# A change to a kernel

A Trainium2 kernel in raw Bass. Each change is traced through the code before it is run; then its result is given, and at the end why.

## The inputs

From the reference program:

~~~python
D_MODEL = 2048
BATCH = 1
SEQ = 256
DEPTH = 1
DEC_BATCH = 1
DEC_SEQ = 32
PAST_LEN = 128
CHUNK = 64
HEAD_DIM = 64
H_A = 12
KV_A = 4
H_IDX = 8
D_IDX = 64
TOPK_MAX = 256
H_B = 10
KV_B = 2
WINDOW = 128
B_PREV = WINDOW // CHUNK
H_C = 10
C_PREV = 8
C_REACH = C_PREV * CHUNK
C_MAX_REL = 256
D_MIX = (H_A + H_B + H_C) * HEAD_DIM
D_FF = 5504
N_BUCKETS = 32
T5_MAX_DIST = 1024
EPS = 1e-6
NEG = -1e30
ATTN_SCALE = HEAD_DIM ** -0.5
IDX_SCALE = (H_IDX * D_IDX) ** -0.5
SPLIT_WIDTHS = (H_A * HEAD_DIM, KV_A * HEAD_DIM, KV_A * HEAD_DIM, H_IDX * D_IDX, D_IDX, H_IDX,
                H_B * HEAD_DIM, KV_B * HEAD_DIM, KV_B * HEAD_DIM,
                H_C * HEAD_DIM, H_C * HEAD_DIM, H_C * HEAD_DIM)
D_IN = sum(SPLIT_WIDTHS)
kernel_name = 'hybrid_streaming_encoder_step'
_drawn_inputs = setup_inputs
def setup_inputs(seed: int = 0) -> dict:
    key = jax.random.key(seed)
    ks = jax.random.split(key, 20)
    nrm = lambda k, shape, s: jax.random.normal(k, shape, jnp.float32) * s
    n_b = min(WINDOW, PAST_LEN)
    n_c = min(C_REACH, PAST_LEN)
    return {
        'x_prompt': nrm(ks[0], (BATCH, SEQ, D_MODEL), 1.0),
        'x_sample': nrm(ks[1], (DEC_BATCH, DEC_SEQ, D_MODEL), 1.0),
        'cache_a_k': nrm(ks[2], (DEPTH, DEC_BATCH, PAST_LEN, KV_A, HEAD_DIM), 1.0),
        'cache_a_v': nrm(ks[3], (DEPTH, DEC_BATCH, PAST_LEN, KV_A, HEAD_DIM), 1.0),
        'cache_a_kidx': nrm(ks[4], (DEPTH, DEC_BATCH, PAST_LEN, D_IDX), 1.0),
        'cache_b_k': nrm(ks[5], (DEPTH, DEC_BATCH, n_b, KV_B, HEAD_DIM), 1.0),
        'cache_b_v': nrm(ks[6], (DEPTH, DEC_BATCH, n_b, KV_B, HEAD_DIM), 1.0),
        'cache_c_k': nrm(ks[7], (DEPTH, DEC_BATCH, n_c, H_C, HEAD_DIM), 1.0),
        'cache_c_v': nrm(ks[8], (DEPTH, DEC_BATCH, n_c, H_C, HEAD_DIM), 1.0),
        'w_in': nrm(ks[9], (DEPTH, D_MODEL, D_IN), D_MODEL ** -0.5),
        'w_out': nrm(ks[10], (DEPTH, D_MIX, D_MODEL), D_MIX ** -0.5),
        'qk_norm': 1.0 + nrm(ks[11], (DEPTH, 6, HEAD_DIM), 0.01),
        'sinks': nrm(ks[12], (DEPTH, H_B), 0.5),
        'c_rel_bias': nrm(ks[13], (DEPTH, 2 * C_MAX_REL + 1, H_C), 0.1),
        't5_rel_bias': nrm(ks[14], (N_BUCKETS, H_A + H_B), 0.1),
        'norm_gains': 1.0 + nrm(ks[15], (DEPTH, 3, D_MODEL), 0.01),
        'w_ffn_gate': nrm(ks[16], (DEPTH, 2, D_MODEL, D_FF), D_MODEL ** -0.5),
        'w_ffn_up': nrm(ks[17], (DEPTH, 2, D_MODEL, D_FF), D_MODEL ** -0.5),
        'w_ffn_down': nrm(ks[18], (DEPTH, 2, D_FF, D_MODEL), D_FF ** -0.5),
    }
def setup_inputs(seed=0):
    import zlib
    import numpy as np
    out = dict(_drawn_inputs(seed))
    spreads = {}
    factors = {'qk_norm': 5.254, 'sinks': 8.0, 'c_rel_bias': 7.729, 't5_rel_bias': 4.903}
    for name, (base, spread) in spreads.items():
        noise = np.random.default_rng([zlib.crc32(name.encode()), seed]).standard_normal(out[name].shape)
        drawn = base * np.exp(spread * noise) if base else spread * noise
        out[name] = __import__('jax').numpy.asarray(drawn.astype(out[name].dtype))
    for name, factor in factors.items():
        out[name] = (out[name] * factor).astype(out[name].dtype)
    return out
~~~

## The kernel

This version passes the check below. Parts that the changes do not touch are left out, as marked.

~~~python
from contextlib import ExitStack
import numpy as np
import concourse.bass as bass
from concourse import mybir
ALU = mybir.AluOpType
ACT = mybir.ActivationFunctionType
AX_X = mybir.AxisListType.X
F32 = mybir.dt.float32
F32R = mybir.dt.float32r
P = 128
HD = 64
CHUNK = 64
H_A, KV_A, H_IDX, H_B, KV_B, H_C = 12, 4, 8, 10, 2, 10
# ... lines 14 to 17 left out
ATTN_SCALE = HD ** -0.5
IDX_SCALE = (H_IDX * HD) ** -0.5
# ... lines 20 to 30 left out
def in_columns():
    widths = (H_A, KV_A, KV_A, H_IDX, 1, H_IDX / HD, H_B, KV_B, KV_B, H_C, H_C, H_C)
    starts = [0]
    for w in widths:
        starts.append(starts[-1] + int(w * HD))
# ... lines 36 to 38 left out
    def heads(a, b):
        return np.concatenate([np.arange(a, a + HD), np.arange(b, b + HD)])
    strips = [whole(qi + i * P) for i in range(4)] + [whole(ki)] + [whole(ka + i * P) for i in range(4)] + [whole(kb), whole(vb)]
    for i in range(5):
        strips += [whole(kc + i * P), whole(qc + i * P), heads(qb + i * HD, qb + (5 + i) * HD), whole(vc + i * P)]
    for i in range(3):
        strips += [heads(qa + (s * 6 + i) * HD, qa + (s * 6 + 3 + i) * HD) for s in range(2)]
    return np.concatenate(strips)
def out_rows():
# ... lines 48 to 50 left out
    return np.concatenate([np.arange(h * HD, (h + 1) * HD) for pair in pairs for h in pair])
# ... lines 52 to 81 left out
def encoder_step(nc, x, cak, cav, caki, cbk, cbv, cck, ccv, w_in, w_out, qk_norm, sinks, c_bias, t5_bias,
                 gains, w_gate, w_up, w_down, onehot,
                 yt, pak, pav, paki, pbk, pbv, pck, pcv, sak, sav, saki, sbk, sbv, sck, scv):
    T_P, T_S = pav.shape[2], sav.shape[2]
# ... lines 86 to 88 left out
    NT = T_P + T_S
    DT, FT = D // P, D_FF // P
    assert T_P == 2 * P and T_S == 32 and PAST == P and w_out.shape[1:] == (16, P)
    assert cbv.shape[2] == P and ccv.shape[2] == P
    C_ROW = c_bias.shape[1]
    K_P, K_S = T_P // 4, (PAST + T_S) // 4
# ... lines 95 to 97 left out
    with ctx:
        def sb(name, shape, dt=F32, scope=ctx):
            return scope.enter_context(nc.sbuf_tensor(name, shape, dt))
        def sem(name):
            return ctx.enter_context(nc.semaphore(name))
# ... lines 103 to 106 left out
        w_hi = [sb(f"w_hi{s}", [P, 16, P], F32R) for s in range(2)]
# ... lines 108 to 111 left out
        with ExitStack() as ffn_scope:
            gu_hi = sb("gu_hi", [P, thirds[0], NT], F32R, ffn_scope)
# ... lines 114 to 116 left out
        ident = sb("ident", [P, P])
        mean_d = sb("mean_d", [P, P])
        mean_hd = sb("mean_hd", [P, P])
        mean_hd2 = sb("mean_hd2", [P, 2])
# ... lines 121 to 130 left out
        warm = gu_hi[:, 0:2, :].rearrange("p k n -> p (k n)")[:, 0:512]
        KEYS = T_P + PAST + T_S
        kt_a = sb("kt_a", [P, 2, KEYS])
        kt_b = sb("kt_b", [P, KEYS])
        kt_i = sb("kt_i", [P, KEYS])
        kc_cache = sb("kc_cache", [P, 5, P])
        v_a = sb("v_a", [P, 4, 2 * P])
        v_b = sb("v_b", [P, 4, P])
        with ExitStack() as scope:
            x_sq = sb("x_sq", [P, DT, NT], F32, scope)
        with ExitStack() as scope:
            g_act = sb("g_act", [P, NT], F32, scope)
            g_sig = sb("g_sig", [P, NT], F32, scope)
            u_act = sb("u_act", [P, NT], F32, scope)
            gu = sb("gu", [P, NT], F32, scope)
            y_t = [sb(f"y_t{s}", [P, NT], F32, scope) for s in range(2)]
# ... lines 147 to 157 stand in the diff
        v_c = sb("v_c", [P, 4, P])
        kt_c = sb("kt_c", [P, KEYS])
        vec_t5 = sb("vec_t5", [H_A + H_B, VEC])
        with ExitStack() as scope:
            t5_rows = sb("t5_rows", [T5_BUCKETS, H_A + H_B], F32, scope)
            hot = sb("hot", [T5_BUCKETS, VEC], F32, scope)
        s_buf = [sb(f"s_buf{s}", [P, 2, T_P]) for s in range(2)]
        s_buf += [z_prep[:, 0:2, 0:T_P], z_prep[:, 2:4, 0:T_P]]
        p_t = [sb(f"p_t{r}", [P, 4, P]) for r in range(3)]
        bias_rev = [sb(f"bias_rev{s}", [P, 2, T_P]) for s in range(2)]
        idx_acc = [sb(f"idx_acc{r}", [P, n]) for r, n in enumerate((2 * P, P, PAST + T_S))]
        a_mask = [sb(f"a_mask{r}", [P, n]) for r, n in enumerate((2 * P, P, PAST + T_S))]
# ... lines 170 to 177 left out
        psum = [ctx.enter_context(nc.psum_tensor(f"bank{b}", [P, 512], F32)) for b in range(8)]
        bank_w = psum[0:2]
        bank_s = psum[2:4]
        bank_t = psum[4:6]
        bank_o = psum[6]
        bank_m = psum[7]
# ... lines 184 to 191 left out
        part_used = sem("wo_strip_half_multiplied")
        x_in = [sem(f"x_loaded{c}") for c in range(4)]
        gains_in = sem("gains_loaded")
        small_in = sem("small_inputs_loaded")
        cache_in = sem("key_caches_loaded")
# ... lines 197 to 202 stand in the diff
        first_in = [[sem(f"first_strip{s}_quarter{q}_loaded") for q in range(4)] for s in range(2)]
        first_hi = sem("first_pair_quarter_hi_ready")
        first_lo = sem("first_pair_quarter_lo_ready")
        second_in = [sem("second_pair_strip_loaded0"), sem("second_pair_strip_loaded1")]
        warm_rdy = sem("warm_tile_set")
# ... lines 208 to 217 left out
        m_done = sem("misc_bank_written")
# ... lines 219 to 254 left out
        pe_passed = sem("narrow_product_begins")
        pool_passed = sem("pool_passed_wait")
        dve_link = sem("vector_step")
        block = ctx.enter_context(nc.Block())
        QUARTERS = [slice(4 * q, 4 * q + 4) for q in range(4)]
# ... lines 260 to 269 stand in the diff
        def buf(ph, s):
            return (ph.n0 + s) % 2
        def raw_tile(ph, j, s):
            n = strip_no(ph, j, s)
            return raw_second[s] if isinstance(n, int) and n in (2, 3) else raw[buf(ph, s)]
# ... lines 275 to 280 left out
        def half_tiles(ph, half):
            return (slice(0, 8), slice(8, ph.tiles))[half ^ (ph.name == "wo")]
# ... lines 283 to 311 left out
        misc_no, norm_no, kout_no, vout_no = {}, {}, {}, {}
        at = 1 + 1
        for step in range(5, 15):
            for it in PREP_ITEMS[step]:
                if it[0] in "nvws":
                    misc_no[it] = at
                    at += 1
# ... lines 319 to 324 left out
        PREP_MISC = range(1 + 1, at)
        def misc_bank(m):
            return bank_o if isinstance(m, int) and m in PREP_MISC and m % 2 == 0 else bank_m
        KEY_NORMS = len(norm_no)
        MISC_CB, MISC_CB0 = 2, at
        MISC_A0 = MISC_CB0 + 4 * MISC_CB
        MISC_A1 = MISC_A0 + 2
        MISC_END = MISC_A1 + 2 * 2 + 1
        VOUT_PREP, KOUT_PREP = len(vout_no), len(kout_no)
        def norm_source(name):
            kt, z, g = {"ka0": (kt_a[:, 0, :], z_prep[:, 0, :], 1), "ka1": (kt_a[:, 1, :], z_prep[:, 1, :], 1),
                        "kb": (kt_b[:, :], z_prep[:, 8, :], 3), "kc": (kt_c[:, :], z_k[:, :], 5)}[name]
            return z, g, [(kt[:, 0:T_P], slice(0, T_P), slice(0, P)), (kt[:, T_P + PAST:KEYS], slice(T_P, NT), slice(0, P))]
# ... lines 338 to 346 left out
        RUN0 = 4 * 6
# ... lines 348 to 352 left out
        def run_sums(v):
# ... lines 354 to 357 left out
            return MISC_A0 + 1 + (body - 5) * 2 + p, body, p
# ... lines 359 to 362 left out
        def s_slot(U, u):
            return (U + u) % 4 if isinstance(U, int) and U >= RUN0 else u % 2
        def wo_bank(j, s):
            return (bank_m, bank_s[1])[s] if isinstance(j, int) and j == 1 else None
        def split_no(ph, j, s, half):
            if ph.name == "wo" and isinstance(j, int) and j == 1:
                return strip_no(ph, 1, 0) * 2 + (1 + s + 2 * half)
            return strip_no(ph, j, s) * 2 + (half + 1)
# ... lines 371 to 377 left out
        def _(sp):
            def pieces(ph, j, s):
                half = [slice(0, 8), slice(8, ph.tiles)]
# ... lines 381 to 389 left out
                return [(raw_tile(ph, j, s)[:, k, :], w[bass.ds(row, P), k, :]) for k in half]
# ... lines 391 to 398 left out
            for ph in phases:
                if ph.name in ("up", "down"):
                    first = 1 if ph.n0 == 0 else 0
                    if first:
# ... lines 403 to 408 left out
                        for c in range(2):
                            sp.dma_start(qk_cols[c * HD:(c + 1) * HD, :], qk_norm).then_inc(small_in, 16)
# ... lines 411 to 413 left out
                        sp.dma_start(kt_a[:, :, T_P:T_P + PAST], cak.rearrange("(t p) k -> p t k", p=P)).then_inc(cache_in, 16)
                        for c in range(2):
                            sp.dma_start(kt_i[c * HD:(c + 1) * HD, T_P:T_P + PAST], caki).then_inc(cache_in, 16)
                        sp.dma_start(kt_b[:, T_P:T_P + PAST], cbk).then_inc(cache_in, 16)
                        sp.dma_start(kc_cache[:, :, :], cck.rearrange("(t p) k -> p t k", p=P)).then_inc(cache_in, 16)
                        sp.dma_start(v_a[:, 2, :], cav[0, 0].rearrange("t h d -> t (h d)")).then_inc(vcache_in, 16)
                        sp.dma_start(v_b[:, 2, :], cbv[0, 0].rearrange("t h d -> t (h d)")).then_inc(vcache_in, 16)
# ... lines 421 to 432 left out
                else:
# ... lines 434 to 436 left out
                    for half in range(2):
                        for s in range(2):
                            sp.wait_ge(lo_rdy, split_no(ph, 1, s, half))
                            dst, src = pieces(ph, 2, s)[1 - half]
                            sp.dma_start(dst, src).then_inc((ld_half if half == 0 else ld_wo)[s], 16)
# ... lines 442 to 451 left out
        def _(pe):
            def products(ph, j, s, rhs, ks, n, first_k, last_k, when=None, bank=None):
                for k in ks:
# ... lines 455 to 459 left out
                    pe.matmul(out, w_hi[b][:, k, :], hi, start=(k == first_k), stop=False)
                    pe.matmul(out, w_hi[b][:, k, :], lo, start=False, stop=False)
                    mm = pe.matmul(out, w_lo[b][:, k, :], hi, start=False, stop=(k == last_k))
                return mm
            def strip(ph, j, s, rhs, when=None, part=(0, None)):
# ... lines 465 to 469 left out
                if a < 8:
                    if a == 0:
                        pe.wait_ge(lo_rdy, n * 2 + 1)
                    mm = products(ph, j, s, rhs, range(a, min(b, 8)), n, 0, ph.tiles - 1, when, bank)
                if b > 8:
                    if a <= 8:
                        pe.wait_ge(lo_rdy, n * 2 + 2)
                    mm = products(ph, j, s, rhs, range(max(a, 8), b), n, 0, ph.tiles - 1, when, bank)
                if b == ph.tiles:
                    mm.then_inc(used, 1)
            def h_rhs(k):
                return h_hi[:, k, :], h_lo[:, k, :]
            def gu_rhs(k):
                return gu_hi[:, k, :], gu_lo[:, k, :]
# ... lines 484 to 490 left out
            def x_norm(index):
                pe.wait_ge(acc_rdy, DT * (index + 1))
                misc_begin([0, 1, MISC_END][index])
                pe.matmul(bank_m[:, 0:NT], mean_d[:, :], sumsq[:, :], start=True, stop=True).then_inc(m_done, 1)
            def head_sum(m, q):
                pe.wait_ge(sq_rdy, q + 1)
                misc_begin(m)
                pe.matmul(misc_bank(m)[:, 0:NT], mean_hd[:, :], sq[:, :], start=True, stop=True).then_inc(m_done, 1)
            def set_sums(m, squares_done, keys, pairs):
                pe.wait_ge(set_sq, squares_done)
                misc_begin(m)
                if keys:
                    pe.matmul(misc_bank(m)[:, 0:NT], mean_hd[:, :].bitcast(F32R), key_hi, start=True, stop=False)
                    pe.matmul(misc_bank(m)[:, 0:NT], mean_hd[:, :].bitcast(F32R), key_lo, start=False, stop=True)
# ... lines 505 to 517 stand in the diff
                if not (paired and b == 1) and not (isinstance(U, int) and U < 1):
                    pe.wait_ge(s_add, U)
                if r == 2:
# ... lines 521 to 527 stand in the diff
                pe.wait_ge(p_rdy, U + 1)
                if not (isinstance(U, int) and U < 2):
                    pe.wait_ge(c_done, U - 1)
                m = ROWS[r]
                if r == 2:
                    settled()
                for c in range(2):
                    if r < 2:
                        for kc in range(NKEY[r] // P):
                            o = (c * (NKEY[r] // P) + kc) * P
                            mm = pe.transpose(bank_t[b][:, o:o + P], s_buf[slot][:, c, kc * P:(kc + 1) * P], ident[:, :])
                    else:
                        pe.transpose(bank_t[b][:, c * P:c * P + m], s_buf[slot][0:m, c, 0:P], ident[0:m, 0:m])
                        mm = pe.transpose(bank_t[b][0:T_S, (2 + c) * P:(2 + c) * P + m], s_buf[slot][0:m, c, P:P + T_S],
                                          ident[0:m, 0:m])
                mm.then_inc(t_done, 1)
            def out_v(U, r, pr, v):
                pe.wait_ge(c_done, U + 1)
                if r == 0 and not (isinstance(pr, int) and pr < 1):
                    pe.wait_ge(olo_rdy, pr)
                out = [bank_o[c * HD:(c + 1) * HD, TOK[r]] for c in range(2)]
                cols = [slice(c * HD, (c + 1) * HD) for c in range(2)]
                if r < 2:
                    nk = NKEY[r] // P
                    for kc in range(nk):
                        for c in range(2):
                            mm = pe.matmul(out[c], v[:, kc, cols[c]], p_t[r][:, c * nk + kc, :], start=(kc == 0), stop=(kc == nk - 1))
                else:
# ... lines 556 to 562 stand in the diff
                kt, v = [kt_c, kt_b], [v_c, v_b]
                def sc(u):
                    p, r = divmod(u, 3)
                    if r == 0:
                        pe.wait_ge(qn_rdy, body * 2 + (p + 1))
                        if p == 0:
# ... lines 569 to 575 stand in the diff
                    p, r = divmod(u, 3)
                    if u == 0:
                        pe.wait_ge(m_free, turn + 1)
# ... lines 579 to 585 stand in the diff
                sc(2)
                sc(3)
                tp(0)
                tp(1)
                piece(2)
                sc(4)
                sc(5)
                tp(2)
                tp(3)
                for u in range(3):
# ... lines 596 to 603 stand in the diff
                order = [11, 12, 13, 14, 15, 8, 9, 10, 6, 7, 0, 3, 1, 4, 2, 5]
                def wo(j, s, first, last):
                    ph, ks = phase["wo"], order[first:last]
                    n, bank = strip_no(ph, j, s), wo_bank(j, s)
                    if first == 0:
# ... lines 609 to 620 left out
                    mm = products(ph, j, s, o_rhs, ks, n, order[0], order[-1], when, bank)
                    if last == 16:
                        mm.then_inc(used, 1)
                    return mm
# ... lines 625 to 648 left out
                def sc(g):
                    body, u = 4 + g // 6, g % 6
                    p, r = divmod(u, 3)
                    if r == 0:
                        pe.wait_ge(qn_rdy, body * 2 + (p + 1))
                    if g == 0:
                        pe.wait_ge(qk_rdy, body + (KEY_NORMS + 1))
# ... lines 656 to 662 stand in the diff
                    body, u = 4 + g // 6, g % 6
                    p, r = divmod(u, 3)
                    if g == 0:
                        pe.wait_ge(m_free, MISC_A0 + 1)
                        pe.wait_ge(vc_ld, body * 16 + 16)
                    out_v(RUN0 + g, r, body * 2 + p, (v_c, v_b)[p] if body == 4 else v_a[:, :, p * P:(p + 1) * P])
                for v in range(14):
# ... lines 670 to 676 stand in the diff
                        pv(g)
                    for g in run_scored(v - 1):
                        tp(g)
                    if run_sums(v):
                        m, body, p = run_sums(v)
                        set_sums(m, a_squares(body, p), False, (p,))
# ... lines 683 to 693 left out
                    wo(j, 1, 0, 16)
            def prep_items(step):
                for it in PREP_ITEMS.get(step, []):
                    if it[0] == "n":
                        head_sum(misc_no[it], norm_no[it])
# ... lines 699 to 705 stand in the diff
                        misc_begin(misc_no[it])
                        pe.wait_ge(evac, phase["prep"].n0 + 5)
                        for t, (a, b) in enumerate(((0, P), (P, 2 * P), (2 * P, NT))):
                            mm = pe.transpose(misc_bank(misc_no[it])[0:b - a, t * H_IDX:(t + 1) * H_IDX], zw[:, a:b], ident[HD:HD + H_IDX, HD:HD + H_IDX])
                        mm.then_inc(m_done, 1)
                    elif it[0] == "i":
# ... lines 712 to 716 left out
                        for c in range(2):
                            half = slice(c * HD, (c + 1) * HD)
                            mm = pe.matmul(psum[2 + u % 2 * 2 + c][0:ROWS[r], 0:NKEY[r]],
                                           z_prep[half, 4 + t, TOK[r]], kt_i[half, KEY0[r]:KEY0[r] + NKEY[r]],
                                           start=True, stop=True)
                        mm.then_inc(iq_done, 1)
            def keep_warm(count):
                for _ in range(count):
                    pe.matmul(bank_m[:, :], warm[:, 0:P], warm, start=True, stop=True)
# ... lines 726 to 729 left out
            def first_pair(ph):
                for q in range(4):
                    for s in range(2):
# ... lines 733 to 737 left out
                            if s == 0:
                                pe.wait_ge(hlo_rdy, k + 1)
                        mm = products(ph, 0, s, h_rhs, range(4 * q, 4 * q + 4), s, 0, DT - 1, when, early_bank(s))
                        if q == 3:
                            mm.then_inc(used, 1)
# ... lines 743 to 748 stand in the diff
                return when
            gated = 0
            for ph in phases:
                if ph.name == "up":
                    if ph.n0 == 0:
# ... lines 754 to 786 left out
                elif ph.name == "cb":
# ... lines 788 to 792 left out
                        pe.wait_ge(evac, i * 4 + ph.n0)
                        attention(i - 1, m, lambda j: strip(ph, i * 2 + j // 2, j % 2, h_rhs),
                                  (m + 1, set_squares(i, 2), True, (0, 1)))
                    cb_body(1)
                    with pe.Fori(2, 5) as i:
# ... lines 798 to 813 stand in the diff
                flat = lambda t: t[0, 0].rearrange("t h d -> t (h d)")
                return v_b, cols, flat(pbv), flat(sbv)[P - T_S:P], 1
            t = int(name[2])
            cols = slice(t * P, (t + 1) * P)
            flat = lambda x: x[0, 0].rearrange("t h d -> t (h d)")[:, cols]
            return v_a, cols, flat(pav), flat(sav), 0
        def k_place(name):
            if name == "ki":
                return kt_i[0:HD, :], paki, saki, 0
            if name == "kb":
                return kt_b, pbk, sbk[:, P - T_S:P], P
            t = int(name[2])
            rows = slice(t * P, (t + 1) * P)
            return kt_a[:, t, :], pak[rows, :], sak[rows, :], 0
        @block.scalar
        def _(act):
            act.dma_start(g_cols[:, :], gains).then_inc(gains_in, 16)
            def split(at, halves=(0, 1)):
                if at is None:
                    return
                ph, j, s = at
# ... lines 835 to 850 left out
                for half in halves:
                    k = half_tiles(ph, half)
                    b = buf(ph, s)
                    act.activation(w_hi[b][:, k, :], raw_tile(ph, j, s)[:, k, :], ACT.Copy).then_inc(hi_rdy, 1)
# ... lines 855 to 861 left out
            def x_norm(index):
                m = [0, 1, MISC_END][index]
                act.wait_ge(m_done, m + 1)
# ... lines 865 to 870 left out
            def deviation(m, q):
                act.wait_ge(m_done, m + 1)
                if not (isinstance(q, int) and q == 0):
                    act.wait_ge(rinv_rdy, q)
                act.activation(sd[:, 0:NT], misc_bank(m)[:, 0:NT], ACT.Sqrt, bias=eps[:, :]).then_inc(m_free, 1)
            def set_deviation(m, b, keys, pairs):
                act.wait_ge(m_done, m + 1)
# ... lines 878 to 887 left out
                act.activation(sd[:, 0 if keys else c0:c1], misc_bank(m)[:, 0 if keys else c0:c1], ACT.Sqrt, bias=eps[:, :])
                c0, c1 = NT + 8 + 2 * pairs[0], NT + 8 + 2 * pairs[-1] + 2
                act.activation(sd[0:T_S, c0:c1], misc_bank(m)[0:T_S, c0:c1], ACT.Sqrt, bias=eps[0:T_S, :]).then_inc(m_free, 1)
            def place_v(m, v, cols):
                act.wait_ge(m_done, m + 1)
                act.activation(v[:, 0:2, cols], misc_bank(m)[:, 0:2 * P].rearrange("p (t c) -> p t c", t=2), ACT.Copy)
                act.activation(v[0:T_S, 3, cols], misc_bank(m)[0:T_S, 2 * P:3 * P], ACT.Copy).then_inc(m_free, 1)
            def exps(U, u, sink, sign=1.0):
                b, r = u % 2, u % 3
                m, n, slot = ROWS[r], NKEY[r], s_slot(U, u)
                act.wait_ge(mx_rdy, U + u + 1)
# ... lines 899 to 904 left out
            def copy_t(U, u):
                b, r = u % 2, u % 3
                act.wait_ge(t_done, U + u + 1)
                if not (isinstance(U, int) and U + u < 3):
                    act.wait_ge(pv_done, U + (u - 2))
                pt = bank_t[b][:, :].rearrange("p (t c) -> p t c", t=4)
                if r < 2:
                    k = 4 - 2 * r
                    a = act.activation(p_t[r][:, 0:k, :], pt[:, 0:k, :], ACT.Copy)
                else:
                    act.activation(p_t[r][:, 0:2, 0:T_S], pt[:, 0:2, 0:T_S], ACT.Copy)
                    a = act.activation(p_t[r][0:T_S, 2:4, 0:T_S], pt[0:T_S, 2:4, 0:T_S], ACT.Copy)
                a.then_inc(c_done, 1)
            def out_hi(U, p, tile):
                act.wait_ge(pv_done, U + (3 * p + 3))
                act.activation(o_hi[:, tile, :], bank_o[:, 0:NT], ACT.Copy).then_inc(ohi_rdy, 1)
            def prep_items(step):
                for it in PREP_ITEMS.get(step, []):
                    if it[0] == "n":
                        z, done = {"ka0": (0, 6), "ka1": (1, 7), "kb": (8, 10)}[it[1]]
                        squares(z_prep[:, z, :], phase["prep"].n0 + done)
                        deviation(misc_no[it], norm_no[it])
                    elif it[0] == "v":
                        v, cols, _, _, _ = v_place(it[1])
                        place_v(misc_no[it], v, cols)
                    elif it[0] == "s":
                        set_deviation(misc_no[it], 0, True, (0, 1))
                    elif it[0] == "w":
                        act.wait_ge(m_done, misc_no[it] + 1)
                        act.activation(w_tok[:, 0:2, :], misc_bank(misc_no[it])[:, 0:2 * H_IDX].rearrange("p (t c) -> p t c", t=2), ACT.Copy)
                        act.activation(w_tok[0:T_S, 2, :], misc_bank(misc_no[it])[0:T_S, 2 * H_IDX:3 * H_IDX], ACT.Copy).then_inc(m_free, 1)
                    elif it[0] == "i":
                        u = it[1]
                        r, _ = idx_units[u]
# ... lines 939 to 941 left out
                        m, n = ROWS[r], NKEY[r]
                        for c in range(2):
                            a = act.activation(s_buf[u % 2][0:m, c, 0:n], psum[2 + u % 2 * 2 + c][0:m, 0:n], ACT.Relu)
                        a.then_inc(irelu, 1)
            def attention_pairs(body, turn, splits, tiles, sums):
                U = body * 6
                for j in range(4):
                    if j == 0:
                        act.wait_ge(v_out, body * 32 + VOUT_PREP * 32)
                        if not (isinstance(body, int) and body == 0):
                            act.wait_ge(pv_done, U)
                        place_v(turn, v_c, slice(0, P))
                    else:
                        if j == 3:
                            out_hi(U, 0, tiles[0])
                        copy_t(U, 2 * j - 2)
                        copy_t(U, 2 * j - 1)
                    if j < 3:
                        exps(U, 2 * j, j == 2)
                        exps(U, 2 * j + 1, j > 0)
                    else:
                        set_deviation(*sums)
                    split(splits[j])
                out_hi(U, 1, tiles[1])
            def last_bodies():
                for v in range(14):
                    j, k = divmod(v, 3)
                    if v == 0:
                        act.wait_ge(v_out, 4 * 32 + VOUT_PREP * 32)
                        act.wait_ge(pv_done, RUN0)
                        place_v(MISC_A0, v_c, slice(0, P))
# ... lines 973 to 975 left out
                    if scored:
                        exps(RUN0, scored[0], v < 3 and scored[0] >= 3, 1.0 if v < 3 else -1.0)
                    if j >= 1 and k < 2:
                        out_hi((j + 3) * 6, k, run_tile(j + 3, k))
                    for g in run_scored(v - 1):
                        copy_t(RUN0, g)
                    if scored:
                        exps(RUN0, scored[1], v < 3 and scored[1] >= 3, 1.0 if v < 3 else -1.0)
# ... lines 984 to 993 left out
            def first_quarter(q):
                k = QUARTERS[q]
                for s in range(2):
                    act.wait_ge(first_in[s][q], 16)
                    ins = act.activation(w_hi[s][:, k, :], raw[s][:, k, :], ACT.Copy)
# ... lines 999 to 1004 left out
                        for t in range(k.start, k.stop):
                            h_upper(0, t)
            def x_squares(half):
                k = slice(8 * half, 8 * half + 8)
                act.activation(x_sq[:, k, :], xT[:, k, :], ACT.Square).then_inc(x_sq_rdy, 1)
# ... lines 1010 to 1015 stand in the diff
                if ph.name == "up":
                    F0 = sum(p.more["size"] for p in phases[:phases.index(ph)] if p.name == "up")
                    def body(j, ph=ph, F0=F0):
                        F = j + F0
                        n = strip_no(ph, j, 0)
# ... lines 1021 to 1040 left out
                        act.activation(gu_hi[:, j, :], gu[:, :], ACT.Copy).then_inc(guh_rdy, 1)
# ... lines 1042 to 1102 left out
        def _(dve):
# ... lines 1104 to 1108 left out
            def split(at, halves=(0, 1)):
                if at is None:
                    return
                ph, j, s = at
                n = strip_no(ph, j, s)
                for half in halves:
                    k = half_tiles(ph, half)
                    dve.wait_ge(hi_rdy, split_no(ph, j, s, half))
                    b = buf(ph, s)
                    dve.tensor_tensor(w_lo[b][:, k, :], raw_tile(ph, j, s)[:, k, :], w_hi[b][:, k, :].bitcast(F32), ALU.subtract)\
# ... lines 1119 to 1134 left out
            def read(n, b, dst, rows=slice(0, P), cols=slice(0, NT)):
                dve.wait_ge(used, n + 1)
                return dve.tensor_tensor(dst, (early_bank(n) or bank_w[b])[rows, cols], rstd[rows, cols], ALU.mult)
            def finish(name, m, q):
# ... lines 1139 to 1144 left out
                for dst, cols, rows in places:
                    ins = dve.scalar_tensor_tensor(dst, z[rows, cols], qk_cols[rows, gain:gain + 1], rinv[rows, cols], ALU.mult, ALU.mult)
                ins.then_inc(qk_rdy, 1)
            def set_inverses(m, b, keys, pairs):
# ... lines 1149 to 1152 left out
                dve.reciprocal(q_scale[0:T_S, c0:c1], sd[0:T_S, NT + c0:NT + c1]).then_inc(scale_rdy, 1)
                if keys:
# ... lines 1155 to 1160 left out
                    for dst, cols, rows in places:
                        ins = dve.scalar_tensor_tensor(dst, z[rows, cols], qk_cols[rows, gain:gain + 1], rinv[rows, cols], ALU.mult, ALU.mult)
                    ins.then_inc(qk_rdy, 1)
            def smax(kind, body, u):
                U = body * 6
                b, r, p = u % 2, u % 3, u // 3
                slot = s_slot(U, u)
                m, n = ROWS[r], NKEY[r]
                dve.wait_ge(qk_done, U + (u // 2 * 2 + 2))
                if not (isinstance(U, int) and U + u < 2):
                    dve.wait_ge(t_done, U + (u - (3 if isinstance(U, int) and U + u >= RUN0 + 2 else 1)))
# ... lines 1172 to 1176 left out
                rev = [slice(None, None, -1), slice(P - 1, None, -1), slice(T_P - 1, T_P - 1 - n, -1)][r]
# ... lines 1178 to 1180 left out
                for c in range(2):
                    x = scale_col(p, r) + c
                    ins = dve.scalar_tensor_tensor(s_buf[slot][0:m, c, 0:n], bank_s[c][0:m, b * T_P:b * T_P + n], q_scale[0:m, x:x + 1],
                                                   bias_rev[p][0:m, c, rev], ALU.mult, ALU.add)
                ins.then_inc(s_add, 1)
                dve.wait_ge(s_add, U + (u + 1))
# ... lines 1187 to 1204 left out
            def inverse(kind, body, u):
                b, r, p = u % 2, u % 3, u // 3
                slot = s_slot(body * 6, u)
                m = ROWS[r]
# ... lines 1209 to 1214 left out
                n = NKEY[r]
# ... lines 1216 to 1221 left out
            def attention_pairs(body, splits, reads, tiles, sums, late):
                for j in range(4):
# ... lines 1224 to 1229 left out
                    else:
                        out_lo(body, 0, tiles[0])
                        reads[j]()
                        set_inverses(*sums)
# ... lines 1234 to 1237 left out
            def last_bodies():
# ... lines 1239 to 1241 left out
                def part(x, half):
                    split(run_strip(x), (half,))
# ... lines 1244 to 1248 left out
                for v in range(12):
                    j, k = divmod(v, 3)
                    g0, g1 = run_scored(v)
                    if k == 0 and j:
                        scales(MISC_A0 + 2 * j - 1, 0, j + 4)
                    smax(*unit(g0))
                    if k == 1 and j:
                        scales(MISC_A0 + 2 * j, 1, j + 4)
# ... lines 1257 to 1279 left out
            def prep_items(step):
                for it in PREP_ITEMS.get(step, []):
                    if it[0] == "n":
                        finish(it[1], misc_no[it], norm_no[it])
                    elif it[0] == "s":
                        set_inverses(misc_no[it], 0, True, (0, 1))
                    elif it[0] == "i":
                        u = it[1]
                        r, t = idx_units[u]
                        m, n = ROWS[r], NKEY[r]
                        dve.wait_ge(irelu, u + 1)
                        if u == 0:
                            dve.wait_ge(m_free, misc_no[("w",)] + 1)
# ... lines 1293 to 1303 left out
            def top_keys(r, first, last):
                m, n, rounds = ROWS[r], NKEY[r], (K_P if r < 2 else K_S) // 8
# ... lines 1306 to 1311 left out
                for _ in range(first, last):
# ... lines 1313 to 1316 left out
            dve.memset(warm.bitcast(F32), 1.0).then_inc(warm_rdy, 1)
            for tile, value in ((mean_d[:, :], 1.0 / D), (eps[:, :], EPS), (mean_hd[:, :], 0.0),
                                (mean_hd[0:HD, 0:HD], 1.0 / HD), (mean_hd2[:, :], 0.0), (mean_hd2[0:HD, 0:1], 1.0 / HD),
                                (mean_hd2[HD:P, 1:2], 1.0 / HD)):
                link(dve.memset(tile, value))
            dve.wait_ge(consts, 1)
            dve.memset(mean_hd[HD:P, HD:P], 1.0 / HD).then_inc(consts, 1)
            def first_quarter(q):
                k = QUARTERS[q]
                for s in range(2):
# ... lines 1327 to 1330 left out
                    ins = dve.tensor_tensor(w_lo[s][:, k, :], raw[s][:, k, :], w_hi[s][:, k, :].bitcast(F32), ALU.subtract)
# ... lines 1332 to 1354 left out
            for ph in phases:
                if ph.name == "up":
                    F0 = sum(p.more["size"] for p in phases[:phases.index(ph)] if p.name == "up")
                    def body(j, ph=ph, F0=F0):
# ... lines 1359 to 1392 left out
                        dve.tensor_tensor(gu_lo[:, j, :], gu[:, :], gu_hi[:, j, :].bitcast(F32), ALU.subtract).then_inc(gul_rdy, 1)
                    bodies(dve, ph, body, peel_first=3 if ph.n0 == 0 else ph.more["first"])
                elif ph.name in ("down", "wo"):
# ... lines 1396 to 1400 left out
                    if h_after:
                        dve.wait_ge(m_done, [0, 1, 2][index])
# ... lines 1403 to 1439 left out
                elif ph.name == "prep":
                    def body(j, ph=ph):
# ... lines 1442 to 1445 left out
                        read(n, buf(ph, 0), z_prep[:, 4 + j * 2, :]).then_inc(evac, 1)
                        split(following(ph, j, 1))
                        read(n + 1, buf(ph, 1), z_prep[:, 4 + j * 2 + 1, :]).then_inc(evac, 1)
# ... lines 1449 to 1453 left out
                    read(n, b, zw, rows=slice(HD, HD + H_IDX))
                    for copy in range(2):
                        for cols, first in ((slice(0, T_P), 0), (slice(T_P, NT), T_P + PAST)):
                            dst = kt_i[copy * HD:(copy + 1) * HD, first:first + cols.stop - cols.start]
                            ins = read(n, b, dst, rows=slice(0, HD), cols=cols)
                    ins.then_inc(evac, 1)
                    dve.wait_ge(evac, n + 1)
                    for t in range(5, ph.strips):
                        split(following(ph, t // 2, t % 2))
                        dst = z_prep[:, t - 5 if t < 9 else t - 1, :]
# ... lines 1464 to 1466 left out
                elif ph.name == "cb":
                    zs = [z_k, z_q[0], z_q[1], z_v]
# ... lines 1469 to 1473 left out
                    def body(i, ph=ph):
                        n = i * 4 + ph.n0
                        m = i * MISC_CB + (MISC_CB0 - MISC_CB)
                        def whole(t):
# ... lines 1478 to 1481 left out
                            else:
                                dve.wait_ge(m_done, m + 1)
# ... lines 1484 to 1493 left out
                    last_bodies()
        @block.gpsimd
        def _(pool):
            pool.memset(ident[:, :], 0.0).then_inc(pool_built, 1)
            pool.wait_ge(pool_built, 1)
# ... lines 1499 to 1504 stand in the diff
            for src, dst in ((cbv, sbv), (ccv, scv)):
                pool.dma_start(dst[0, 0, 0:P - T_S], src[0, 0, T_S:P]).then_inc(misc_out, 16)
            for src, dst in ((cbk, sbk), (cck, sck)):
                pool.dma_start(dst[:, 0:P - T_S], src[:, T_S:P]).then_inc(misc_out, 16)
            pool.wait_ge(cache_in, 16 * 5)
# ... lines 1510 to 1513 left out
            def windows(first, step, count, apart):
                return bass.AP(vec_dram.tensor, first * VEC, [[step * VEC, count], [1, P], [apart * VEC, 2], [1, T_P]])
            c_win = bass.AP(c_bias.tensor, C_ROW - VEC, [[2 * C_ROW, 5], [1, P], [C_ROW, 2], [1, T_P]])
            win = {"c": c_win, "b": windows(H_A, 1, 5, 5),
                   "a0": windows(0, 1, 3, 3), "a1": windows(6, 1, 3, 3)}
            def load_bias(kind, at, p, body):
# ... lines 1520 to 1522 left out
                pool.dma_start(bias_rev[p][:, :, :], win[kind][at]).then_inc(bias_ld[p], 16)
                if kind in "bc":
                    pool.wait_ge(bias_ld[p], body * 16 + 16)
                    settled()
                    if kind == "b":
                        pool.memset(bias_rev[p][CHUNK:P, :, T_P - CHUNK:T_P], NEG).then_inc(window_msk, 1)
# ... lines 1529 to 1533 left out
            def place_c_cache(i):
                pool.tensor_copy(kt_c[:, T_P:T_P + PAST], kc_cache[:, i, :]).then_inc(kc_rdy, 1)
                pool.wait_ge(kc_rdy, i + 1)
                settled()
                pool.dma_start(v_c[:, 2, :], ccv_t[:, bass.ds(i * P, P)]).then_inc(vc_ld, 16)
            ccv_t = ccv[0, 0].rearrange("t h d -> t (h d)")
            def place_q(b, p, n_done, number, gain):
# ... lines 1541 to 1545 left out
                pool.tensor_scalar(q_n[p][:, :], z[:, :], qk_cols[:, gain:gain + 1], ATTN_SCALE, ALU.mult, ALU.mult).then_inc(qn_rdy, 1)
                pool.wait_ge(qn_rdy, b * 2 + (p + 1))
                settled()
            def key_squares(b, n_done):
                pool.wait_ge(evac, n_done)
                settled()
                pool.tensor_tensor(sq_set[0], z_k[:, :], z_k[:, :], ALU.mult).then_inc(key_sq, 1)
                pool.wait_ge(key_sq, b * 2 + 1)
                settled()
                pool.tensor_copy(key_hi, sq_set[0]).then_inc(key_sq, 1)
                pool.wait_ge(key_sq, b * 2 + 2)
                settled()
                pool.tensor_tensor(key_lo, sq_set[0], key_hi.bitcast(F32), ALU.subtract).then_inc(set_sq, 1)
                pool.wait_ge(set_sq, set_squares(b, 0))
                settled()
            def square(z, which, n_done, number):
                pool.wait_ge(evac, n_done)
                settled()
                pool.tensor_tensor(sq_set[which], z[:, :], z[:, :], ALU.mult).then_inc(set_sq, 1)
                pool.wait_ge(set_sq, number)
                settled()
            def store_v(m, v, cols, prompt, sample, first):
                pool.wait_ge(m_free, m + 1)
                settled()
                pool.dma_start(prompt.rearrange("(t p) c -> p t c", p=P), v[:, first:2, cols]).then_inc(v_out, 16)
                pool.dma_start(sample, v[0:T_S, 3, cols]).then_inc(v_out, 16)
            def store_k(kt, prompt, sample, first):
                pool.dma_start(prompt, kt[:, first:T_P]).then_inc(k_out, 16)
                pool.dma_start(sample, kt[:, T_P + PAST:KEYS]).then_inc(k_out, 16)
            flat = lambda x: x[0, 0].rearrange("t h d -> t (h d)")
            def store_c(m, i):
                cols = bass.ds(i * P, P)
                store_v(m, v_c, slice(0, P), flat(pcv)[:, cols], flat(scv)[P - T_S:P, cols], 0)
                pool.wait_ge(qk_rdy, i + (KEY_NORMS + 1))
                settled()
                store_k(kt_c, pck[cols, :], sck[cols, P - T_S:P], 0)
# ... lines 1582 to 1588 left out
            for step in range(5, 15):
# ... lines 1590 to 1595 left out
                for it in PREP_ITEMS[step]:
                    if it[0] == "v":
                        store_v(misc_no[it], *v_place(it[1]))
# ... lines 1599 to 1605 left out
            def attend(body, nxt, at, turn, project):
                U, b = body * 6, body + 1
                if project == "cb":
                    key_squares(b, b * 4 + (cb.n0 + 1))
                if turn is not None:
                    store_c(turn, body)
                if nxt:
                    load_bias(nxt[0], at, 0, b)
# ... lines 1614 to 1618 left out
                if nxt and nxt[0] == "c":
                    pool.wait_ge(pv_done, U + 3)
                    settled()
                    place_c_cache(at)
                if nxt:
                    load_bias(nxt[1], at, 1, b)
# ... lines 1625 to 1629 left out
            attend(4, ("a0", "a1"), 0, MISC_A0, "a")
# ... lines 1631 to 1637 left out
def kernel(**inputs):
# ... lines 1639 to 1658 left out
    seq, dec, width = shape["x_prompt"][1], shape["x_sample"][1], shape["x_prompt"][2]
    rows = np.concatenate([laid["x_prompt"][0], laid["x_sample"][0]])
    add_input("x", rows.T.reshape(width // P, P, seq + dec).transpose(1, 0, 2))
# ... lines 1662 to 1665 left out
    outs = [(seq, KV_A, HD), (seq, KV_A, HD), (seq, 1, HD), (window, KV_B, HD), (window, KV_B, HD), (seq, H_C, HD), (seq, H_C, HD),
            (dec, KV_A, HD), (dec, KV_A, HD), (dec, 1, HD), shape["cache_b_k"][2:], shape["cache_b_v"][2:],
            shape["cache_c_k"][2:], shape["cache_c_v"][2:]]
    keys = (0, 2, 3, 5, 7, 9, 10, 12)
    args.append(nc.dram_tensor("out_y", (width, seq + dec), F32, kind="ExternalOutput").ap())
# ... lines 1671 to 1681 left out
~~~

## The check

Each version is built for the chip and then run in the instruction-level simulator with its race detector on. The run must end, and the outputs must be finite and agree with the reference within bounds. A version can fail by a data race, a semaphore race, a deadlock, NaN or inf, wrong values, a read of memory that it has not written, or a refusal by the build. The simulator fills memory that was never written with NaN and refuses most reads of bytes that still belong to an earlier tile. The race detector takes semaphore waits and drains, with what follows from them, as order. Queue order serves between TensorE's matmuls and transposes, except in the row-tile case below; on another engine it does not order a compute instruction's write after an earlier compute instruction's read, whatever the distance. It also counts as data races, when nothing orders them, two engines on one PSUM bank and 32-partition quadrant, reads included; two matmuls from different row tiles of one tiling mode into one bank and quadrant; and two Pool instructions in which different Q7 cores both read or both write the same 16 partitions, the cores being counted from each operand's start partition. A wait on an engine's compute instruction covers its earlier compute instructions. Most reads of SBUF or PSUM bytes last written under another tensor's name are refused, padding included.

## Change 1, to the kernel above

~~~diff
--- before.py
+++ after.py
@@ -147,11 +147,16 @@
         z_prep = sb("z_prep", [P, 10, NT])
         z_q = [sb(f"z_q{s}", [P, NT]) for s in range(2)]
         z_k = sb("z_k", [P, NT])
-        z_v = sb("z_v", [P, NT])
+        WIDE = T_P + P
+        z_v_wide = sb("z_v", [P, WIDE])
+        z_v = z_v_wide[:, 0:NT]
         zw = z_v[HD:HD + H_IDX, :]
-        q_n = [sb(f"q_n{s}", [P, NT]) for s in range(2)]
+        q_wide = [sb(f"q_n{s}", [P, WIDE]) for s in range(2)]
+        q_n = [q[:, 0:NT] for q in q_wide]
         sq = sb("sq", [P, NT])
-        sq_set = [z_prep[:, 4 + i, :] for i in range(3)]
+        sq_room = z_prep[:, 4:8, :].rearrange("p k n -> p (k n)")
+        sq_wide = [sq_room[:, at:at + WIDE] for at in (0, NT, NT + WIDE)]
+        sq_set = [t[:, 0:NT] for t in sq_wide]
         key_hi, key_lo = o_hi[:, 5, :], o_lo[:, 5, :]
         sd = sb("sd", [P, NT + 12])
         rinv = sb("rinv", [P, NT])
@@ -197,6 +202,7 @@
         vcache_in = sem("v_cache_loaded")
         pool_built = sem("pool_constants_cleared")
         consts = sem("constants_built")
+        pads_rdy = sem("unused_rows_and_columns_cleared")
         t5_done = sem("t5_vectors_multiplied")
         t5_rdy = sem("t5_vectors_copied")
         vec_out = sem("bias_vectors_stored")
@@ -260,10 +266,12 @@
         def early_bank(n):
             return psum[2 + n] if isinstance(n, int) and n < 4 else None
         TOK = [slice(P, 2 * P), slice(0, P), slice(T_P, NT)]
+        FULL = [slice(P, 2 * P), slice(0, P), slice(T_P, WIDE)]
         ROWS = [P, P, T_S]
         NKEY = [T_P, P, PAST + T_S]
         KEY0 = [0, 0, T_P]
         CONSTS = 2
+        PADS = 7
         IN_STRIP = {"prep": 0, "cb": 11, "a": 31}
         def strip_no(ph, j, s):
             return j * 2 + (ph.n0 + s)
@@ -505,13 +513,13 @@
                 for p in pairs:
                     for r in range(3):
                         c = NT + scale_col(p, r)
-                        mm = pe.matmul(misc_bank(m)[0:ROWS[r], c:c + 2], sq_set[1 + p][:, TOK[r]], mean_hd2[:, :], start=True, stop=True)
+                        mm = pe.matmul(misc_bank(m)[:, c:c + 2], sq_wide[1 + p][:, FULL[r]], mean_hd2[:, :], start=True, stop=True)
                 mm.then_inc(m_done, 1)
-            def turn_rows(m, tile, sample0):
+            def turn_rows(m, tile, width=T_S):
                 misc_begin(m)
                 for t in range(2):
                     pe.transpose(misc_bank(m)[:, t * P:(t + 1) * P], tile[:, t * P:(t + 1) * P], ident[:, :])
-                pe.transpose(misc_bank(m)[0:T_S, 2 * P:3 * P], tile[:, sample0:sample0 + T_S], ident[:, :]).then_inc(m_done, 1)
+                pe.transpose(misc_bank(m)[0:width, 2 * P:3 * P], tile[:, T_P:T_P + width], ident[:, :]).then_inc(m_done, 1)
             def settled():
                 pe.sem_inc(pe_passed, 1)
             def scores(U, r, b, q, kt, paired):
@@ -521,7 +529,7 @@
                     settled()
                 for c in range(2):
                     half = slice(c * HD, (c + 1) * HD)
-                    mm = pe.matmul(bank_s[c][0:ROWS[r], b * T_P:b * T_P + NKEY[r]], q[half, TOK[r]],
+                    mm = pe.matmul(bank_s[c][:, b * T_P:b * T_P + NKEY[r]], q[half, FULL[r]],
                                    kt[half, KEY0[r]:KEY0[r] + NKEY[r]], start=True, stop=True)
                 mm.then_inc(qk_done, 1)
             def turn_p(U, r, b, slot):
@@ -556,7 +564,7 @@
                     for c in range(2):
                         pe.matmul(out[c], v[:, 2, cols[c]], p_t[r][:, c, 0:T_S], start=True, stop=False)
                     for c in range(2):
-                        mm = pe.matmul(out[c], v[0:T_S, 3, cols[c]], p_t[r][0:T_S, 2 + c, 0:T_S], start=False, stop=True)
+                        mm = pe.matmul(out[c], v[:, 3, cols[c]], p_t[r][:, 2 + c, 0:T_S], start=False, stop=True)
                 mm.then_inc(pv_done, 1)
             def attention(body, turn, piece, sums):
                 U, pr = body * 6, body * 2
@@ -569,7 +577,7 @@
                             pe.wait_ge(qk_rdy, body + (KEY_NORMS + 1))
                     if u == 2:
                         pe.wait_ge(kc_rdy, body + 1)
-                    scores(U + u, r, u % 2, q_n[p], kt[p], True)
+                    scores(U + u, r, u % 2, q_wide[p], kt[p], True)
                 def tp(u):
                     turn_p(U + u, u % 3, u % 2, u % 2)
                 def pv(u):
@@ -579,7 +587,7 @@
                         pe.wait_ge(vc_ld, body * 16 + 16)
                     out_v(U + u, r, pr + p, v[p])
                 piece(0)
-                turn_rows(turn, z_v, T_P)
+                turn_rows(turn, z_v_wide, P)
                 sc(0)
                 sc(1)
                 piece(1)
@@ -596,8 +604,8 @@
                     pv(u)
                 piece(3)
                 tp(4)
+                set_sums(*sums)
                 tp(5)
-                set_sums(*sums)
                 for u in range(3, 6):
                     pv(u)
             def last_bodies():
@@ -656,7 +664,7 @@
                     if g == 2:
                         pe.wait_ge(kc_rdy, body + 1)
                     kt = (kt_c, kt_b)[p] if body == 4 else kt_a[:, p, :]
-                    scores(RUN0 + g, r, g % 2, q_n[p], kt, True)
+                    scores(RUN0 + g, r, g % 2, q_wide[p], kt, True)
                 def tp(g):
                     turn_p(RUN0 + g, g % 3, g % 2, s_slot(RUN0, g))
                 def pv(g):
@@ -670,7 +678,7 @@
                     piece(v)
                     if v == 0:
                         pe.wait_ge(evac, phase["a"].n0)
-                        turn_rows(MISC_A0, z_v, T_P)
+                        turn_rows(MISC_A0, z_v_wide, P)
                     for g in run_scored(v):
                         sc(g)
                     for g in run_outputs(v):
@@ -699,7 +707,7 @@
                     elif it[0] == "v":
                         tile, strips = {"va0": (2, 8), "va1": (3, 9), "vb": (9, 11)}[it[1]]
                         pe.wait_ge(evac, phase["prep"].n0 + strips)
-                        turn_rows(misc_no[it], z_prep[:, tile, :], T_P)
+                        turn_rows(misc_no[it], z_prep[:, tile, :])
                     elif it[0] == "s":
                         set_sums(misc_no[it], set_squares(0, 2), True, (0, 1))
                     elif it[0] == "w":
@@ -743,6 +751,7 @@
             pe.wait_ge(warm_rdy, 1)
             keep_warm(13)
             pe.wait_ge(consts, CONSTS)
+            pe.wait_ge(pads_rdy, PADS)
             def h_when(index):
                 def when(k):
                     pe.wait_ge(hlo_rdy, DT * index + k + 1)
@@ -798,16 +807,6 @@
                         cb_body(i)
                 elif ph.name == "a":
                     last_bodies()
-            for _ in range(5):
-                for c in range(2):
-                    half = slice(c * HD, (c + 1) * HD)
-                    pe.matmul(psum[2 + c][:, 0:NT], w_hi[0][half, 0, :], gu_hi[half, 0, :], start=True, stop=True)
-            for _ in range(4):
-                pe.matmul(psum[4][:, :], w_hi[0][:, 0, :], warm, start=True, stop=True)
-            for _ in range(5):
-                pe.matmul(psum[5][:, 0:2 * P], w_hi[0][:, 0, :], warm[:, 0:2 * P], start=True, stop=True)
-            for _ in range(5):
-                pe.matmul(psum[6][0:3 * P // 4, 0:NT], w_hi[0][:, 0, 0:3 * P // 4], gu_hi[:, 0, :], start=True, stop=True)
         def v_place(name):
             if name == "vb":
                 cols = slice(0, P)
@@ -1010,6 +1009,7 @@
             act.wait_ge(warm_rdy, 1)
             act.activation(table_first[:, :], warm[:, 0:3].bitcast(F32), ACT.Copy)
             act.wait_ge(gains_in, 16)
+            act.wait_ge(pads_rdy, PADS)
             for q in range(4):
                 first_quarter(q)
             for ph in phases:
@@ -1499,6 +1499,9 @@
             pool.affine_select(out=ident[:, :], in_=ident[:, :], compare_op=ALU.not_equal, fill=1.0, base=0,
                                pattern=[[-1, P]], channel_multiplier=1).then_inc(consts, 1)
             pool.wait_ge(consts, 1)
+            for pad in (z_v_wide[:, NT:WIDE], q_wide[0][:, NT:WIDE], q_wide[1][:, NT:WIDE], p_t[2][:, 2:4, 0:T_S],
+                        v_a[:, 3, :], v_b[:, 3, :], v_c[:, 3, :]):
+                pool.memset(pad, 0.0).then_inc(pads_rdy, 1)
             def settled():
                 pool.sem_inc(pool_passed, 1)
             pool.wait_ge(hlo_rdy, DT)
~~~

### Trace

1. The diff, hunk by hunk.
- H1: `WIDE = T_P + P` = 384, with NT = 288. `z_v` and `q_n[0..1]` grow to [P, 384], and the old names become views 0:288. `sq_wide` are 384-wide views of `z_prep[:, 4:8]` at flat offsets 0, 288 and 672.
- H2: new semaphore `pads_rdy`.
- H3: `FULL[2] = 256:384`, `PADS = 7`.
- H4: the `set_sums` matmuls use FULL and write 128 partitions. `turn_rows` takes a `width`.
- H5: `scores` uses `q[half, FULL[r]]` and writes all partitions of `bank_s[c]`.
- H6: the second matmul pair of `out_v` for r=2 contracts over 128 partitions of `v[:, 3]` and `p_t[2][:, 2+c]`.
- H7, H10: `scores` gets `q_wide`.
- H8, H11: `turn_rows(.., z_v_wide, P)`.
- H9: `set_sums` moves ahead of `tp(5)`.
- H12: prep `turn_rows` keeps width 32.
- H13, H15: PE and ACT wait `pads_rdy` >= 7.
- H14: trailing filler matmuls removed.
- H16: seven Pool memsets.

2. Space. Three tiles grow by 96 × 4 = 384 B each, 1152 B per partition. Many allocations are left out, so no total can be formed.

3. `pads_rdy`. The tuple has seven pads, each `then_inc(pads_rdy, 1)`, and both waits ask for the full 7, so only one set of increments meets them. Do they deadlock? The memsets follow only `pool.wait_ge(pool_built, 1)`, met by Pool's own memset of `ident`, and `pool.wait_ge(consts, 1)`, and precede `pool.wait_ge(hlo_rdy, DT)`. `consts` reaches 1 from Pool's own `affine_select`, and DVE's increment waits for it. Pool needs nothing from PE or ACT first, so no cycle forms.

4. The memsets against each other. The check counts two Pool instructions in which different Q7 cores both read or both write the same 16 partitions, counted from the operand's start partition. All seven pads start at partition 0 with 128 partitions, as does `ident`. The Trainium skill, "GPSIMD Engine Reference", states that core k serves partitions 16k..16k+15, so each partition keeps its core. The pads lie in seven different tensors. Closed.

5. The memsets against other writers of the same bytes.
- `p_t[2][0:T_S, 2:4, 0:T_S]` and `v_*[0:T_S, 3]` are later written by ACT (`copy_t`, `place_v`), after `act.wait_ge(pads_rdy, PADS)`.
- SP loads `v_a[:, 2, :]` and `v_b[:, 2, :]`: index 2, while the pads are index 3. Disjoint.
- DVE writes `z_v` columns 0:288 and Pool writes `q_n` columns 0:288. The pads are 288:384.
- `store_v` reads `v[0:T_S, 3]` after `m_free`, which follows ACT's wait.

Do the pads alias scoped tiles? `x_sq` (16 × 288 × 4 = 18432 B) and the `g_act` … `y_t` group (6 × 1152 = 6912 B) are freed before `z_prep` is allocated, so later tiles may reuse that start. Offsets from there: `z_prep` 0..11520, `z_q` to 13824, `z_k` to 14976, `z_v` 14976..16512 with its pad at 16128..16512, `q_n0` 16512..18048 with its pad at 17664..18048, `q_n1` from 18048 with its pad at 19200..19584. The FFN group stays inside `z_prep`. `x_sq` reaches 18432 and so covers the pads of `z_v` and `q_n0`.

6. Following that overlap. It holds if a freed scope's bytes are handed to the next tile, which is the purpose of these scopes, and the check names most reads of bytes "last written under another tensor's name" as refused. Byte 16128 is `x_sq` row 14 (14 × 1152 = 16128), columns 0..95. Byte 17664 is row 15 (from 17280), columns 96..191. The writer is `act.activation(x_sq[:, k, :], xT[:, k, :], ACT.Square)` in `x_squares(1)`, rows 8..15.

Two orders are possible:
- The memsets come first and `x_squares(1)` overwrites the pads under the name `x_sq`. Nothing rewrites columns 288:384 afterwards. Then `turn_rows(turn, z_v_wide, P)` reads `tile[:, 256:384]` and `scores` reads `q_wide[0][half, 256:384]`, both bytes last written as `x_sq`: a refused read.
- The two writes are unordered: a data race.

7. Which order holds? The call of `x_squares` is not printed. Lines 1010 to 1015 stand in the diff: the `warm_rdy` wait, the `table_first` copy, the `gains_in` wait, the quarter loop and the phase loop, with no call among them. `def x_squares` ends at line 1009, directly above. Every call on ACT therefore comes after `act.wait_ge(pads_rdy, PADS)`, either inside `first_quarter` (lines 999 to 1004 left out) or in the phase loop. The memsets complete before ACT writes `x_sq`, so that pair is ordered and no race arises. DVE readers of `x_sq` follow `x_sq_rdy`. The first order of step 6 applies: the pads end up owned by `x_sq`. This assumes `x_squares(1)` is called at least once, which `x_sq_rdy` and the 16-row shape imply.

8. First read of a stale pad. The last transpose of the prep `turn_rows` reads `z_prep[:, tile, 256:288]` only. In `attention`, `turn_rows(turn, z_v_wide, P)` comes before `sc(0)`, and it reads `z_v` columns 288:384, bytes 16128..16512. That is met in the first cb body. `sc(2)` with p=0 would hit the `q_n0` pad next.

9. `sq_wide`. The room is 4 × 288 = 1152 elements, and the last view ends at 672 + 384 = 1056, in bounds. `sq_set[1]` is 288..576, and its pad 576..672 is `z_prep[:, 6, 0:96]`. `sq_set[2]` is 672..960, and its pad 960..1056 is in row 7. Prep writes rows 4..7 under `z_prep` through `read(n, .., z_prep[:, 4 + j * 2, :])` and `4 + j * 2 + 1`. The values are finite, and they reach only partitions 32..127, while ACT uses `sd[0:T_S, c0:c1]`. Row 7 is newly overwritten by `square`. Whether the indexer matmuls on `z_prep[half, 4 + t]` have finished by then depends on lines left out.

10. PSUM. `scores` for r=2 now writes all four quadrants of `bank_s[c]`, as r=0 and r=1 do under `wait_ge(s_add, U)`. `smax` waits for both units of a pair through `qk_done`. The wide transpose writes `misc_bank(m)[:, 256:384]` after `misc_begin(m)`, within 512 columns. `set_sums` moved by one call on PE and keeps its own waits on `set_sq` and `misc_begin`. Pool's squares wait on `evac`, which DVE raises as it reads the strips of `piece(0)` to `piece(2)`, and these precede `set_sums` on PE. `tp(4)` precedes it, but no printed wait ties `set_sq` to `tp(5)`.

11. H6 values. Rows 32..127 of `v[:, 3]` and `p_t[2][:, 2+c, 0:32]` stay zero, since those tiles lie outside `x_sq`: `v_a` and `v_b` sit before it, `v_c` and `p_t` after 18432. The sum is unchanged. The removed filler block of H14 held no waits or increments.

12. Weighing. Semaphores, Pool cores and PSUM use close. The byte sum puts two of the pads inside the freed `x_sq`, and ACT writes `x_sq` after the memsets. The first wide `turn_rows` should then read bytes that belong to another tensor. The finding rests on freed space being reused from its start. Without that reuse the version would pass, the riskiest access being that same read, closed by `pe.wait_ge(pads_rdy, PADS)`. The forecast is a refused read of stale memory.

Verdict before the run: it reads memory that it has not written, or goes out of bounds (chance of passing: 22 in 100).

### Result

The version read memory that it had not written, or went out of bounds.

~~~text
RuntimeError: Attempt to read data for sbuf tensor q_n0 (id: 54) accessed memory that's potentially conflicting with
  - x_sq (line 100, 
~~~

## Trying a fix

Steps 6 and 7 found this. `q_n0` (id 54) is the reading tensor; line 100, the `sb` return, belongs to `x_sq`; the rest is cut. Step 8 expected `z_v` first. Both pads can lie in bytes outside `x_sq`; moving them there needs no later memset or wait.

~~~diff
--- before.py
+++ after.py
@@ -148,4 +148,7 @@
         z_q = [sb(f"z_q{s}", [P, NT]) for s in range(2)]
         z_k = sb("z_k", [P, NT])
+        sq = sb("sq", [P, NT])
+        rinv = sb("rinv", [P, NT])
+        kt_c = sb("kt_c", [P, KEYS])
         WIDE = T_P + P
         z_v_wide = sb("z_v", [P, WIDE])
@@ -154,5 +157,4 @@
         q_wide = [sb(f"q_n{s}", [P, WIDE]) for s in range(2)]
         q_n = [q[:, 0:NT] for q in q_wide]
-        sq = sb("sq", [P, NT])
         sq_room = z_prep[:, 4:8, :].rearrange("p k n -> p (k n)")
         sq_wide = [sq_room[:, at:at + WIDE] for at in (0, NT, NT + WIDE)]
@@ -160,7 +162,5 @@
         key_hi, key_lo = o_hi[:, 5, :], o_lo[:, 5, :]
         sd = sb("sd", [P, NT + 12])
-        rinv = sb("rinv", [P, NT])
         v_c = sb("v_c", [P, 4, P])
-        kt_c = sb("kt_c", [P, KEYS])
         vec_t5 = sb("vec_t5", [H_A + H_B, VEC])
         with ExitStack() as scope:
~~~

`sq`, `rinv` and `kt_c` add 1152 + 1152 + 1664 bytes after 14976, so `z_v` starts at 18944, past the 18432 bytes of `x_sq`, with `q_n` behind it. The total space is unchanged. The moved tiles now reuse `x_sq` bytes; their printed writes likely follow its last read, through `m_done` or waits left out. The widened `sq_set` and the earlier `set_sums` could still hide a second fault. Chance of passing: 69 in 100.

The patched version passed the check.

The run bears out the overlap of `q_n0` with `x_sq`; for the `z_v` pad it shows only that the new place passes. The patch cures the aliasing and keeps the whole change, though it was not run on a chip. In exchange `sq`, `rinv` and `kt_c` reuse `x_sq` bytes, partly on left-out order.

## Why change 1 failed

The check refuses most reads of bytes last written under another tensor's name. By the printed waits, Pool's memset filled the `q_n0` pad before ACT's `x_squares(1)`, whose call is not printed, wrote `x_sq` over the same bytes, and no printed line filled the pad again. The overlay also stood in the original kernel, where `q[half, TOK[r]]` stopped at column 288, inside what `place_q` had written. The likely refused read is `sc(2)`, the first to take 256:384. By the printed lines only the checker objects: pad columns feed output partitions 32..127, and `smax` reads `bank_s[c][0:m, ...]` with m = 32 (not run on a chip).

The trace in hindsight. Steps 5 to 7 decided it: the byte sum and the order of the ACT write after the memsets. The sums recount correctly.

Steps 8 and 12 named the wrong read as the one refused: step 8 gave "First read of a stale pad" as `z_v`, and step 12 said "The first wide `turn_rows`". The refused read was of `q_n0`, which step 8 ranked second. Step 6 had also counted the wide `z_v` read as refused, although it stands ahead of `sc(2)` in the same queue and was not. Why it was not is left open by the printed lines.

Steps 5 and 6 guessed reuse from the freed start, and step 7 rested on the unprinted `x_squares` call. Steps 9 and 10 leaned on left-out waits; the patched version keeps that code and passed, which settles them in the simulator.

To carry over. When part of a tile is filled once and read later, add up the allocation offsets and check whether another tile that shares those bytes is written between the fill and any of those reads.
